# A change to a kernel

A Trainium2 kernel in raw Bass. Each change is traced through the code before it is run; then its result is given, and at the end why.

## The inputs

From the reference program:

~~~python
D_MODEL = 1024
BATCH = 1
SEQ = 1024
DEPTH = 2
DEC_BATCH = 1
DEC_SEQ = 32
PAST_LEN = 256
CHUNK = 64
N_AB_LAYERS = (DEPTH + 1) // 2
N_C_LAYERS = DEPTH // 2
A_WIDTH = D_MODEL // 2
B_WIDTH = D_MODEL // 2
B_GROUPS = 8
B_HEAD_DIM = B_WIDTH // B_GROUPS
GMLP_CHUNK = 128
CONV_A_WIDTH = 31
C_WIDTH = D_MODEL
CONV_C_WIDTH = 3
D_FF = 2816
CONV_F_WIDTH = 3
EPS = 1e-6
kernel_name = "hybrid_streaming_conv_gmlp_encoder_step"
_drawn_inputs = setup_inputs
def setup_inputs(seed: int = 0) -> dict:
    key = jax.random.key(seed)
    ks = jax.random.split(key, 24)
    nrm = jax.random.normal
    f32 = jnp.float32
    d = D_MODEL
    return {
        "x_prompt": nrm(ks[0], (BATCH, SEQ, d), f32),
        "x_sample": nrm(ks[1], (DEC_BATCH, DEC_SEQ, d), f32),
        "state_conv_a": 0.5 * nrm(ks[2], (N_AB_LAYERS, DEC_BATCH, CONV_A_WIDTH - 1, A_WIDTH), f32),
        "state_conv_c": nrm(ks[3], (N_C_LAYERS, DEC_BATCH, CONV_C_WIDTH - 1, C_WIDTH), f32),
        "state_ffn": nrm(ks[4], (DEPTH, DEC_BATCH, CONV_F_WIDTH - 1, D_FF), f32),
        "norm_mix": 1.0 + 0.05 * nrm(ks[5], (DEPTH, d), f32),
        "norm_ffn": 1.0 + 0.05 * nrm(ks[6], (DEPTH, d), f32),
        "norm_final": 1.0 + 0.05 * nrm(ks[7], (d,), f32),
        "w_in_ab": nrm(ks[8], (N_AB_LAYERS, d, 2 * A_WIDTH + 2 * B_WIDTH), f32) * d ** -0.5,
        "conv_a_w": nrm(ks[9], (N_AB_LAYERS, CONV_A_WIDTH, A_WIDTH), f32) * CONV_A_WIDTH ** -0.5,
        "conv_a_b": 0.02 * nrm(ks[10], (N_AB_LAYERS, A_WIDTH), f32),
        "ln_a_g": 1.0 + 0.05 * nrm(ks[11], (N_AB_LAYERS, A_WIDTH), f32),
        "ln_a_b": 0.02 * nrm(ks[12], (N_AB_LAYERS, A_WIDTH), f32),
        "ln_v_g": 1.0 + 0.05 * nrm(ks[13], (N_AB_LAYERS, B_WIDTH), f32),
        "ln_v_b": 0.02 * nrm(ks[14], (N_AB_LAYERS, B_WIDTH), f32),
        "ws_b": nrm(ks[15], (N_AB_LAYERS, B_GROUPS, GMLP_CHUNK, GMLP_CHUNK), f32) * GMLP_CHUNK ** -0.5,
        "bs_b": 1.0 + 0.05 * nrm(ks[16], (N_AB_LAYERS, B_GROUPS, GMLP_CHUNK), f32),
        "w_out_ab": nrm(ks[17], (N_AB_LAYERS, A_WIDTH + B_WIDTH, d), f32) * (A_WIDTH + B_WIDTH) ** -0.5,
        "w_in_c": nrm(ks[18], (N_C_LAYERS, d, 3 * C_WIDTH), f32) * d ** -0.5,
        "conv_c_w": nrm(ks[19], (N_C_LAYERS, CONV_C_WIDTH, C_WIDTH), f32) * CONV_C_WIDTH ** -0.5,
        "w_out_c": nrm(ks[20], (N_C_LAYERS, C_WIDTH, d), f32) * C_WIDTH ** -0.5,
        "w_up": nrm(ks[21], (DEPTH, d, 2 * D_FF), f32) * d ** -0.5,
        "conv_f_w": nrm(ks[22], (DEPTH, CONV_F_WIDTH, D_FF), f32) * CONV_F_WIDTH ** -0.5,
        "w_down": nrm(ks[23], (DEPTH, D_FF, d), f32) * D_FF ** -0.5,
    }
def setup_inputs(seed=0):
    import zlib
    import numpy as np
    out = dict(_drawn_inputs(seed))
    spreads = {}
    factors = {'conv_a_b': 2.819, 'ln_a_b': 5.895, 'ln_v_b': 3.01}
    for name, (base, spread) in spreads.items():
        noise = np.random.default_rng([zlib.crc32(name.encode()), seed]).standard_normal(out[name].shape)
        drawn = base * np.exp(spread * noise) if base else spread * noise
        out[name] = __import__('jax').numpy.asarray(drawn.astype(out[name].dtype))
    for name, factor in factors.items():
        out[name] = (out[name] * factor).astype(out[name].dtype)
    return out
~~~

## The kernel

This version passes the check below. Parts that the changes do not touch are left out, as marked.

~~~python
import numpy as np
import concourse.bass as bass
from concourse import mybir
from contextlib import ExitStack
F32 = mybir.dt.float32
F32R = mybir.dt.float32r
ALU = mybir.AluOpType
ACT = mybir.ActivationFunctionType
P = 128
D = 1024
SEQ = 1024
DEC = 32
DFF = 2816
AW = 512
TAPS_A = 31
EPS = 1e-6
KD = D // P
SAMPLE = SEQ + 2
COLS = 1062
CH = COLS // 3
ROW_TILES = 9
# ... lines 22 to 24 left out
HA = TAPS_A - 1
A_COLS = HA + SEQ + HA + DEC
AO_COLS = A_COLS - HA
AO_SAMPLE = SEQ + HA
POOL_TAPS = 10
DVE_TAPS = TAPS_A - POOL_TAPS
_SIZES = [("gain", 5 * KD), ("conv_a_w", 4 * TAPS_A), ("conv_a_b", 4), ("ln_a_g", 4), ("ln_a_b", 4),
# ... lines 32 to 39 left out
AB_SLABS = 24
JOB_A = [0, 2, 4, 14]
JOB_V = [6, 7, 9, 11]
JOB_VT = [8, 10, 12, 13]
JOB_S = [16, 18, 20, 22]
# ... lines 45 to 51 stand in the diff
C_JOBS = 56
JOB0 = [0, AB_JOBS, AB_JOBS + FF_JOBS, AB_JOBS + FF_JOBS + C_JOBS]
SLAB0 = [0, AB_SLABS, AB_SLABS + FF_SLABS, AB_SLABS + FF_SLABS + C_SLABS]
N_SLABS = AB_SLABS + 2 * FF_SLABS + C_SLABS
N_JOBS = JOB0[3] + FF_JOBS
def _jobs_after_slab():
    after = []
# ... lines 59 to 63 left out
    after += [JOB_DOWN_B + 2 * (s + 1) for s in range(4)]
    after += [JOB_DOWN_A + 2 * (s + 1) for s in range(4)]
# ... lines 66 to 76 left out
def evacuated(job):
    return job + 1 if isinstance(job, int) and job < JOB_V[0] else job - 7
# ... lines 79 to 82 left out
def build(nc, x_in, slabs, consts_in, mix_in, bs_in, lnv_in, y_out, a_state, c_state, f_state, v_out):
    with ExitStack() as ctx:
        def sb(name, cols, dt=F32):
            return ctx.enter_context(nc.sbuf_tensor(name, [P, cols], dt))
        def sem(name):
            return ctx.enter_context(nc.semaphore(name))
# ... lines 89 to 100 left out
        ident = sb("ident", P)
# ... lines 102 to 109 left out
        rstd = sb("rstd", ROW_TILES)
        neg_mean = sb("neg_mean", ROW_TILES)
# ... lines 112 to 116 left out
        psum = ctx.enter_context(nc.psum_tensor("psum", [P, 8, 512], F32))
        def cst(name, at, n=1):
            return const[:, bass.ds(OFF[name] + at, n)]
        x_t = x[:].rearrange("p (m n) -> p m n", m=KD)
        hi_t = xg_hi[:].rearrange("p (m n) -> p m n", m=KD)
# ... lines 122 to 133 left out
        tmp = [work[:, 4 * A_COLS + i * COLS:4 * A_COLS + (i + 1) * COLS] for i in range(2)]
        at = 4 * A_COLS + 2 * COLS
        tap_prod = [sumsq[:, 0:AO_COLS], work[:, at:at + AO_COLS]]
        conv_acc = psum[:, 6:8, :].rearrange("p a b -> p (a b)")
        first_square = [work[:, m * COLS:(m + 1) * COLS] for m in range(KD)]
# ... lines 139 to 150 left out
        x_loaded = [sem(f"x_loaded{m}") for m in range(KD)]
# ... lines 152 to 157 left out
        tile_done = sem("tile_done")
        tile_evacuated = sem("tile_evacuated")
        xg_hi_ready = sem("xg_hi_ready")
        xg_ready = sem("xg_ready")
        square_ready = sem("square_ready")
# ... lines 163 to 176 left out
        glu_written = sem("glu_written")
        a_tap = sem("a_tap")
        a_tap_product = sem("a_tap_product")
        a_pool_sum = sem("a_pool_sum")
        a_conv_done = sem("a_conv_done")
        a_acc_s = sem("a_acc_s")
# ... lines 183 to 185 left out
        ln_spread = sem("ln_spread")
        ln_copied = sem("ln_copied")
# ... lines 188 to 190 left out
        row_stats = sem("row_stats")
# ... lines 192 to 194 left out
        neg_mean_ready = sem("neg_mean_ready")
# ... lines 196 to 206 left out
        def _(sp):
            def load_slab(n, slot):
                sp.dma_start(raw[:, slot * SLAB:(slot + 1) * SLAB],
                             slabs[bass.ds(n, 1), :, :].rearrange("s p n -> p (s n)")).then_inc(raw_loaded[slot], 16)
            def load_slabs(first, end):
                for n in range(first, end):
                    sp.wait_ge(weights_ready, n - 1)
                    load_slab(n, n % 2)
# ... lines 215 to 223 stand in the diff
            load_slabs(2, 4)
            sp.wait_ge(xg_ready, KD)
            sp.wait_ge(squares_summed, sums_before(1))
            sp.dma_start(mix_w, mix_in.rearrange("p (g i) -> p g i", g=8)).then_inc(mix_loaded, 16)
# ... lines 228 to 233 left out
            sp.wait_ge(tile_evacuated, evacuated(JOB_S[3]))
            sp.wait_ge(v_stored, 16)
            sp.wait_ge(a_conv_done, 6)
            load_x(0)
            load_x(1)
# ... lines 239 to 248 left out
            sp.wait_ge(glu_written, 20)
# ... lines 250 to 258 left out
            for m in range(KD):
# ... lines 260 to 263 left out
                sp.dma_start(y_out[m * P:(m + 1) * P, :], x_t[:, m, :]).then_inc(stored, 16)
            sp.wait_ge(stored, 16 * (3 + KD))
        @block.tensor
        def _(pe):
            def split_product(out, w_at, slot, hi, lo, start, stop):
                s = slice(slot * SLAB + w_at * P, slot * SLAB + (w_at + 1) * P)
                nc.tensor.matmul(out, w_hi[:, s], hi, start=start, stop=False)
                nc.tensor.matmul(out, w_hi[:, s], lo, start=False, stop=False)
                return nc.tensor.matmul(out, w_lo[:, s], hi, start=False, stop=stop)
# ... lines 273 to 278 stand in the diff
                        last = split_product(bank(pset, c), k, slot, hi_t[:, k, cols], lo_t[:, k, cols],
                                             k == 0, k == KD - 1)
                return last
            def banks_free(job):
                if isinstance(job, int) and JOB_V[0] <= job - 2 <= JOB_VT[3]:
                    pe.wait_ge(v_evacuated, job - 2 - JOB_V[0] + 1)
                elif not isinstance(job, int) or job >= 2:
                    pe.wait_ge(tile_evacuated, evacuated(job - 2))
            def up_job(job, slab, pset, slot, fresh=None):
                banks_free(job)
                pe.wait_ge(weights_ready, slab + 1)
                if fresh is None:
                    up_part(pset, slot, range(KD)).then_inc(tile_done, 1)
                else:
                    for k in range(KD):
                        pe.wait_ge(xg_ready, KD * fresh + k + 1)
                        last = up_part(pset, slot, [k])
                    last.then_inc(tile_done, 1)
            def down_jobs(job, slab, acts, act0, n_k, pset, slot, between=None):
                pe.wait_ge(weights_ready, slab + 1)
                for m in range(8 // n_k):
                    banks_free(job + m)
                    for k in range(n_k):
# ... lines 302 to 305 left out
                        for c in range(3):
                            cols = slice(c * CH, (c + 1) * CH)
                            last = split_product(bank((pset + m) % 2, c), m * n_k + k, slot,
                                                 ah_t[:, act0 + k, cols], al_t[:, act0 + k, cols],
                                                 k == 0, k == n_k - 1)
                    last.then_inc(tile_done, 1)
            def rms_stats(p, tail):
                pe.wait_ge(squares_summed, sums_before(p + 1))
                if p == 0:
                    nc.tensor.matmul(psum[0:DEC, tail, CH + 20:CH + 21], sumsq[:, SAMPLE:SAMPLE + DEC],
                                     ones[:, 0:1], start=True, stop=True)
                for t in range(ROW_TILES):
                    last = nc.tensor.matmul(psum[:, tail, CH + 2 + t:CH + 3 + t], sumsq[:, t * P:(t + 1) * P],
                                            ones[:, 0:1], start=True, stop=True)
                last.then_inc(stats_ready, 1)
            def rms_spread(p, tail):
                pe.wait_ge(r_col_ready, p + 1)
                for t in range(ROW_TILES):
                    n = min(P, COLS - t * P)
                    out = psum[:, 6 + t // 4, (t % 4) * P:(t % 4 + 1) * P] if t < 8 else \
                        psum[:, tail, CH + 30:CH + 30 + n]
                    last = nc.tensor.matmul(out, r_col[:, t:t + 1].to_broadcast([P, P]), ident[:, 0:n],
                                            start=True, stop=True)
                last.then_inc(r_spread, 1)
# ... lines 330 to 342 stand in the diff
                pe.wait_ge(v_evacuated, JOB_V[c] - JOB_V[0] + 1)
                banks_free(job)
                for t in range(8):
                    nc.tensor.transpose(psum[:, s + t // 4, (t % 4) * P:(t % 4 + 1) * P],
                                        tmp[c % 2][:, t * P:(t + 1) * P], ident[:])
                nc.tensor.transpose(psum[0:DEC, s + 2, 0:P], tmp[c % 2][:, SAMPLE:SAMPLE + DEC],
                                    ident[:]).then_inc(tile_done, 1)
            def mix(c):
# ... lines 351 to 353 left out
                for h in range(2):
# ... lines 355 to 362 left out
                    nc.tensor.matmul(psum[rows, s + 2, 0:DEC], v_rows[0:DEC, 8, 64 * g:64 * g + 64],
                                     mix_w[0:DEC, g, 0:DEC], start=True, stop=True)
                    last = nc.tensor.matmul(psum[rows, s + 2, DEC + P:2 * DEC + P], ones[0:DEC, :],
                                            mix_w[0:DEC, g, 0:DEC], start=True, stop=True)
                last.then_inc(tile_done, 1)
            def a_rows(t):
                if t == 0:
                    pe.wait_ge(a_conv_done, 8)
                if t >= 2:
                    pe.wait_ge(row_stats, ROW_TILES + t - 1)
                n = P if t < 8 else DEC
                at_col = t * P if t < 8 else AO_SAMPLE
                for c in range(4):
# ... lines 376 to 400 stand in the diff
            for q in range(4):
                up_job(2 + q, 2 + q, q % 2, q % 2)
            up_job(6, 6, 0, 0)
            up_job(7, 7, 1, 1)
# ... lines 405 to 412 left out
            pe.wait_ge(v_ready, ROW_TILES)
            pe.wait_ge(mask_set, 1)
            for c in range(4):
                mix(c)
                up_job(JOB_S[c] + 1, 12 + c, 1, c % 2)
# ... lines 418 to 424 stand in the diff
                job, slab, act = JOB0[p], SLAB0[p], ACT0[p]
                s0 = job % 2
                phase_start(p)
                up_job(job + 2, slab + 2, s0, 0)
                up_job(job + 3, slab + 3, 1 - s0, 1)
                with pe.Fori(0, (FF_BLOCKS - 1) // 2) as i:
                    for q in range(2):
                        j = i * 24 + (job + 4 + 12 * q)
                        s = i * 12 + (slab + 4 + 6 * q)
# ... lines 434 to 437 left out
                j, s = job + FF_JOBS - 8, slab + FF_SLABS - 2
# ... lines 439 to 442 left out
            for half in range(2):
                job, slab = JOB0[2] + 28 * half, SLAB0[2] + 16 * half
# ... lines 445 to 455 left out
        def _(pool):
            nc.gpsimd.memset(ident[:], 0.0).then_inc(consts_made, 1)
# ... lines 458 to 470 left out
            def pool_taps(c, first, end):
                for i in range(first, end):
# ... lines 473 to 475 left out
                    if i == 1:
                        if c >= 2:
                            pool.wait_ge(a_conv_done, 2 * (c - 1))
# ... lines 479 to 482 left out
                    nc.gpsimd.tensor_tensor(pool_sum[c % 2], a, tap_prod[(POOL_TAPS * c + i) % 2],
                                            ALU.add).then_inc(a_pool_sum, 1)
            def row_rstd(n):
                pool.wait_ge(var_ready, n)
                nc.gpsimd.tensor_tensor(rstd[:], var_eps[:], minus_half[:], ALU.pow).then_inc(rstd_ready, 1)
            split_lo(0, 0)
            split_lo(1, 1)
            for m in (1, 2, 3):
                pool.wait_ge(square_ready, m + 1)
                if m > 1:
                    pool.wait_ge(early_sum, m - 1)
                nc.gpsimd.tensor_tensor(sumsq[:, 0:COLS], first_square[0] if m == 1 else sumsq[:, 0:COLS],
                                        first_square[m], ALU.add).then_inc(early_sum, 1)
            r_of_frames(0)
            split_lo(2, 0)
            for slot in range(2, 19):
                split_lo(slot + 1, (slot + 1) % 2)
                for c, first, end in A_PLAN.get(slot, ()):
# ... lines 501 to 507 stand in the diff
                split_lo(i * 2 + 21, 1)
                split_lo(i * 2 + 22, 0)
            split_lo(25, 1)
            for p in (1, 2, 3):
# ... lines 512 to 518 left out
            for n, m in enumerate(POOL_Y):
                pool.wait_ge(x_scaled, n + 1)
                pool.wait_ge(r_ready, 10)
                nc.gpsimd.tensor_tensor(x_t[:, m, :], x_t[:, m, :], r_rows[:], ALU.mult).then_inc(y_ready_pool, 1)
        @block.scalar
        def _(act):
            def split_hi(n, slot, after):
                act.wait_ge(raw_loaded[slot], n * 8 + (16 - 8 * slot))
                if after is not None:
                    act.wait_ge(tile_done, after)
                s = slice(slot * SLAB, (slot + 1) * SLAB)
                nc.scalar.activation(w_hi[:, s], raw[:, s], ACT.Copy).then_inc(weights_hi, 1)
# ... lines 531 to 547 stand in the diff
                        act.wait_ge(squares_summed, sums_before(p) + m - 2)
                    out = square[m % 2]
                nc.scalar.activation(out, x_t[:, m, :], ACT.Square).then_inc(square_ready, 1)
                if p == 4 and m in POOL_Y:
                    act.wait_ge(square_ready, KD * p + m + 1)
                    nc.scalar.activation(x_t[:, m, :], x_t[:, m, :], ACT.Identity,
                                         scale=cst("gain", p * KD + m)).then_inc(x_scaled, 1)
            def hidden_hi(a, par, slot):
                act.wait_ge(product_done, a + 1)
                nc.scalar.activation(ah_t[:, slot, :], prod[par], ACT.Copy).then_inc(act_hi_ready, 1)
# ... lines 558 to 560 left out
            def tap_products(c, first, end):
                for i in range(first, end):
                    if i == 0:
                        act.wait_ge(glu_written, 4 * (c + 2))
                    n = POOL_TAPS - 1
                    used = n * c - 1 if i == 0 else n * c if i == 1 else n * c + max(1, i - 2)
                    if used > 0:
                        act.wait_ge(a_pool_sum, used)
                    k = DVE_TAPS + i
                    nc.scalar.activation(tap_prod[(POOL_TAPS * c + i) % 2], a_in[c][:, k:k + AO_COLS], ACT.Identity,
                                         scale=cst("conv_a_w", c * TAPS_A + k)).then_inc(a_tap_product, 1)
# ... lines 572 to 584 stand in the diff
                act.wait_ge(tile_done, job + 1)
                if c == 0:
                    act.wait_ge(glu_written, 16)
                if c >= 2:
                    act.wait_ge(tile_done, JOB_VT[c - 2] + 1)
                nc.scalar.activation(tmp[c % 2].rearrange("p (c n) -> p c n", c=3),
                                     psum[:, 3 * (job % 2):3 * (job % 2) + 3, 0:CH],
                                     ACT.Copy).then_inc(v_evacuated, 1)
            def v_rows_out_of_psum(c):
                job = JOB_VT[c]
                s = 3 * (job % 2)
                act.wait_ge(tile_done, job + 1)
                nc.scalar.activation(v_rows[:, 0:8, c * P:(c + 1) * P],
                                     psum[:, s:s + 2, :].rearrange("p a (b f) -> p (a b) f", f=P), ACT.Copy)
                nc.scalar.activation(v_rows[0:DEC, 8, c * P:(c + 1) * P], psum[0:DEC, s + 2, 0:P],
                                     ACT.Copy).then_inc(v_evacuated, 1)
            def v_norm():
                act.wait_ge(neg_mean_ready, 1)
                for t in reversed(range(ROW_TILES)):
                    n = P if t < 8 else DEC
                    nc.scalar.activation(v_rows[0:n, t, :], v_rows[0:n, t, :], ACT.Identity,
                                         scale=rstd[0:n, t:t + 1],
                                         bias=neg_mean[0:n, t:t + 1]).then_inc(v_ready, 1)
# ... lines 608 to 628 stand in the diff
                if slot in (13, 14, 15, 16):
                    b_hi(slot - 13)
                for c, first, end in A_PLAN.get(slot, ()):
# ... lines 632 to 646 stand in the diff
                                     ACT.Copy).then_inc(act_hi_ready, 1)
            for s in range(4):
                hi(21 + s)
                for m in (2 * s, 2 * s + 1):
                    make_xg(1, m, JOB_DOWN_A + m)
            def last_down(p, job, slab):
                hi(slab + 1)
                for m in range(4):
                    make_xg(p + 1, m, job + m)
                hi(slab + 2)
                for m in range(4, 8):
                    make_xg(p + 1, m, job + m)
            def ffn(p):
                job, slab, a0, t0 = JOB0[p], SLAB0[p], ACT0[p], CONV0[p]
# ... lines 661 to 678 left out
            for half in range(2):
                job, slab, a0 = JOB0[2] + 28 * half, SLAB0[2] + 16 * half, ACT0[2] + 4 * half
# ... lines 681 to 694 left out
        def _(dve):
# ... lines 696 to 699 left out
            def times_r(job, pset, out):
                dve.wait_ge(tile_done, job + 1)
                dve.tensor_tensor(cols3(out), tile3(pset), r_3, ALU.mult).then_inc(tile_evacuated, 1)
            def sum_squares(p, m):
                dve.wait_ge(square_ready, KD * p + m + 1)
# ... lines 705 to 710 left out
                dve.scalar_tensor_tensor(lo_t[:, m, :], x_t[:, m, :], cst("gain", p * KD + m),
                                         hi_t[:, m, :].bitcast(F32), ALU.mult,
                                         ALU.subtract).then_inc(xg_ready, 1)
            def clear_pad():
                dve.memset(sumsq[:, COLS:ROW_TILES * P], 0.0).then_inc(pad_cleared, 1)
            def add_down(job, pset, m, loaded=None):
                if loaded is not None:
                    dve.wait_ge(x_loaded[m], loaded)
                dve.wait_ge(tile_done, job + 1)
                dve.wait_ge(tile_evacuated, evacuated(job - 1))
                dve.tensor_tensor(cols3(x_t[:, m, :]), tile3(pset), cols3(x_t[:, m, :]),
                                  ALU.add).then_inc(tile_evacuated, 1)
# ... lines 723 to 734 left out
            def rms(p, tail):
                dve.wait_ge(stats_ready, p + 1)
                dve.tensor_scalar(mean_sq[:], psum[:, tail, CH + 2:CH + 2 + ROW_TILES], 1.0 / D, EPS, ALU.mult,
                                  ALU.add).then_inc(mean_sq_ready, 1)
                dve.wait_ge(r_spread, p + 1)
                dve.tensor_copy(r_rows[:, 0:1024], psum[:, 6:8, :].rearrange("p a b -> p (a b)")).then_inc(r_ready, 1)
                dve.tensor_copy(r_rows[:, 1024:COLS],
                                psum[:, tail, CH + 30:CH + 30 + COLS - 1024]).then_inc(r_ready, 1)
                dve.wait_ge(r_ready, 2 * (p + 1))
            def conv3(t, par, w_at, w_name, state_at, state_name, new, new_at):
                g = conv_in[par]
                last_frames = g[:, 992:1060].rearrange("p (a b) -> p a b", b=34)[:, :, 32:34]
                dve.tensor_scalar(new[:, bass.ds(new_at, 4)].rearrange("p (a b) -> p a b", a=2), last_frames,
                                  1.0, None, ALU.mult).then_inc(state_saved, 1)
                dve.tensor_scalar(g[:, SAMPLE:SAMPLE + 2], cst(state_name, state_at, 2), 1.0, None,
                                  ALU.mult).then_inc(history_set, 1)
                dve.wait_ge(history_set, t + 1)
                dve.tensor_scalar(conv_out[par], g[:, 0:COLS], cst(w_name, w_at), None,
                                  ALU.mult).then_inc(conv_tap, 1)
                for k in (1, 2):
                    dve.wait_ge(conv_tap, t * 3 + k)
                    dve.scalar_tensor_tensor(conv_out[par], g[:, k:k + COLS], cst(w_name, w_at + k), conv_out[par],
                                             ALU.mult, ALU.add).then_inc(conv_tap, 1)
# ... lines 758 to 767 left out
            for m in range(5, KD):
                dve.wait_ge(square_ready, m + 1)
                if m > 5:
                    dve.wait_ge(squares_summed, m - 5)
                dve.tensor_tensor(first_square[4], first_square[4], first_square[m],
                                  ALU.add).then_inc(squares_summed, 1)
            dve.wait_ge(squares_summed, 3)
            dve.wait_ge(early_sum, 3)
            dve.tensor_tensor(sumsq[:, 0:COLS], sumsq[:, 0:COLS], first_square[4],
                              ALU.add).then_inc(squares_summed, 1)
            dve.wait_ge(squares_summed, sums_before(1))
            for c in range(4):
                dve.memset(a_in[c][:, 0:HA], 0.0).then_inc(glu_written, 1)
# ... lines 781 to 806 stand in the diff
                    part = pool_sum[c % 2]
# ... lines 808 to 813 stand in the diff
                dve.tensor_tensor(a[:, HA:HA + SEQ], tmp[0][:, 0:SEQ], tmp[1][:, 0:SEQ],
                                  ALU.mult).then_inc(glu_written, 1)
                dve.tensor_tensor(a[:, A_COLS - DEC:A_COLS], tmp[0][:, SAMPLE:SAMPLE + DEC],
                                  tmp[1][:, SAMPLE:SAMPLE + DEC], ALU.mult).then_inc(glu_written, 1)
                dve.tensor_copy(a[:, HA + SEQ:HA + SEQ + HA], cst("state_a", c * HA, HA)).then_inc(glu_written, 1)
                dve.wait_ge(glu_written, 4 + 4 * c + 3)
                last_frames = a[:, 992:A_COLS].rearrange("p (a b) -> p a b", b=62)[:, :, 32:62]
                dve.tensor_copy(new_a[:, c * 2 * HA:(c + 1) * 2 * HA].rearrange("p (a b) -> p a b", a=2),
                                last_frames).then_inc(glu_written, 1)
            mv_t = mv[:].rearrange("p (t s) -> p t s", s=2)
            def row_moment(seen, t, rows):
                n = P if t < 8 else DEC
                dve.bn_stats(bn[0:n, 6 * t:6 * t + 6], rows).then_inc(row_stats, 1)
                dve.wait_ge(row_stats, seen + 1)
                dve.bn_aggr(mv[0:n, 2 * t:2 * t + 2], bn[0:n, 6 * t:6 * t + 6]).then_inc(row_moments, 1)
            def neg_mean_rstd(n):
                dve.wait_ge(rstd_ready, n)
                dve.scalar_tensor_tensor(neg_mean[:], mv_t[:, :, 0], -1.0, rstd[:], ALU.mult,
                                         ALU.mult).then_inc(neg_mean_ready, 1)
            def v_statistics():
# ... lines 834 to 837 left out
                dve.wait_ge(row_moments, ROW_TILES)
                dve.scalar_tensor_tensor(var_eps[:, 0:8], mean_sq[:, 0:8], EPS, mv_t[:, 0:8, 1], ALU.mult, ALU.add)
                dve.scalar_tensor_tensor(var_eps[0:DEC, 8:9], mean_sq_s[0:DEC, :], EPS, mv_t[0:DEC, 8:9, 1],
                                         ALU.mult, ALU.add).then_inc(var_ready, 1)
            def v_sample():
                dve.wait_ge(v_ready, ROW_TILES)
                dve.wait_ge(mix_loaded, 48)
                dve.tensor_tensor(lnv_g, lnv_g, v_rows[0:DEC, 8, :], ALU.mult).then_inc(v_sample_ready, 1)
                dve.wait_ge(v_sample_ready, 1)
                dve.tensor_tensor(lnv_g, lnv_g, lnv_b, ALU.add).then_inc(v_sample_ready, 1)
            def mixed(c):
                s = 3 * (JOB_S[c] % 2)
                g, b = cst("ln_v_g", c), cst("ln_v_b", c)
                dve.wait_ge(tile_done, JOB_S[c] + 1)
                dve.scalar_tensor_tensor(mix_bias[:, 0:P], psum[:, s + 2, DEC:DEC + P], b, mix_b[:, c, :],
                                         ALU.mult, ALU.add).then_inc(mix_bias_ready, 1)
                dve.scalar_tensor_tensor(mix_bias[:, P:P + DEC], psum[:, s + 2, DEC + P:2 * DEC + P], b,
                                         mix_b[:, c, 0:DEC], ALU.mult, ALU.add).then_inc(mix_bias_ready, 1)
                dve.wait_ge(mix_bias_ready, 2 * (c + 1))
                dve.scalar_tensor_tensor(tmp[1][:, 0:SEQ].rearrange("p (n i) -> p n i", i=P),
                                         psum[:, s:s + 2, :].rearrange("p a (b i) -> p (a b) i", i=P), g,
                                         mix_bias[:, 0:P].rearrange("p (a i) -> p a i", a=1).to_broadcast([P, 8, P]),
                                         ALU.mult, ALU.add)
                dve.scalar_tensor_tensor(tmp[1][:, SAMPLE:SAMPLE + DEC], psum[:, s + 2, 0:DEC], g,
                                         mix_bias[:, P:P + DEC], ALU.mult, ALU.add).then_inc(tile_evacuated, 1)
            def gated_b(c):
                job = JOB_S[c] + 1
                times_r(job, job % 2, tmp[0])
                dve.wait_ge(tile_evacuated, evacuated(job))
                dve.tensor_tensor(tmp[0], tmp[0], tmp[1], ALU.mult).then_inc(product_done, 1)
            def b_low(c):
# ... lines 869 to 901 stand in the diff
                dve.wait_ge(a_rows_ready, t + 1)
                row_moment(ROW_TILES + t, t, psum[0:P if t < 8 else DEC, 6 + t % 2, :])
                if t in (3, 7):
                    m = ROWS_FROM + t // 4
# ... lines 906 to 917 stand in the diff
            def a_low(c):
                dve.wait_ge(act_hi_ready, 4 + c + 1)
                dve.tensor_tensor(al_t[:, c, 0:SEQ], a_out[c][:, 0:SEQ], ah_t[:, c, 0:SEQ].bitcast(F32),
# ... lines 921 to 932 stand in the diff
                    dve.memset(g[:, 0:2], 0.0)
            def gate_tile(l, job, pset, t, f, par):
                times_r(job, pset, conv_in[par][:, 2:])
                dve.wait_ge(tile_evacuated, evacuated(job))
                at_f = f + l * FF_TILES
                conv3(t, par, at_f * 3, "conv_f_w", at_f * 2, "state_f", new_f, at_f * 4)
            def up_tile(job, pset, s, par):
                times_r(job, pset, prod[par])
                dve.wait_ge(tile_evacuated, evacuated(job))
                dve.wait_ge(silu_done, s + 1)
                dve.tensor_tensor(prod[par], prod[par], factor[par], ALU.mult).then_inc(product_done, 1)
# ... lines 944 to 975 left out
            def c_tile(job, c):
# ... lines 977 to 980 left out
                dve.wait_ge(tile_evacuated, evacuated(job + 1))
                dve.tensor_tensor(conv_in[par][:, 2:], factor[par], prod[par], ALU.mult).then_inc(factor_ready, 1)
# ... lines 983 to 985 left out
                dve.wait_ge(tile_evacuated, evacuated(job + 2))
                dve.wait_ge(conv_tap, 3 * (CONV0[p] + c + 1))
                dve.tensor_tensor(prod[par], prod[par], conv_out[par], ALU.mult).then_inc(product_done, 1)
            for half in range(2):
# ... lines 990 to 995 left out
                for m in range(KD):
                    add_down(job + 12 + m, (s0 + m) % 2, m)
                    if m == 0:
                        hidden_lo(ACT0[p] + 4 * half + 3, 1, 3)
                if half == 0:
                    for m in range(KD):
                        add_down(job + 20 + m, (s0 + m) % 2, m)
                else:
                    last_down(p, job + 20, s0)
            ffn(3)
            rms(4, 0)
            for m in (m for m in range(KD) if m not in POOL_Y):
# ... lines 1008 to 1016 stand in the diff
        lead = a.reshape(-1, a.shape[-1] // P, P)
        return lead.transpose(2, 1, 0).reshape(P, -1)
    i = {k: np.asarray(v) for k, v in inputs.items()}
    xt = np.zeros((D, COLS), np.float32)
    xt[:, 0:SEQ] = i["x_prompt"][0].T
# ... lines 1022 to 1097 left out
~~~

## The check

Each version is built for the chip and then run in the instruction-level simulator with its race detector on. The run must end, and the outputs must be finite and agree with the reference within bounds. A version can fail by a data race, a semaphore race, a deadlock, NaN or inf, wrong values, a read of memory that it has not written, or a refusal by the build. The simulator fills memory that was never written with NaN and refuses most reads of bytes that still belong to an earlier tile. The race detector takes semaphore waits and drains, with what follows from them, as order. Queue order serves between TensorE's matmuls and transposes, except in the row-tile case below; on another engine it does not order a compute instruction's write after an earlier compute instruction's read, whatever the distance. It also counts as data races, when nothing orders them, two engines on one PSUM bank and 32-partition quadrant, reads included; two matmuls from different row tiles of one tiling mode into one bank and quadrant; and two Pool instructions in which different Q7 cores both read or both write the same 16 partitions, the cores being counted from each operand's start partition. A wait on an engine's compute instruction covers its earlier compute instructions. Most reads of SBUF or PSUM bytes last written under another tensor's name are refused, padding included.

## Change 1, to the kernel above

~~~diff
--- before.py
+++ after.py
@@ -45,7 +45,8 @@
 JOB_DOWN_B = 24
 JOB_DOWN_A = 32
 AB_JOBS = 40
-ROWS_FROM = 4
+ROWS_FROM = 2
+SPREAD_STEP = 13
 FF_SLABS = 6 * FF_BLOCKS
 FF_JOBS = 12 * FF_BLOCKS
 C_SLABS = 32
@@ -215,9 +216,8 @@
             def load_x(m):
                 sp.dma_start(x_t[:, m, :], x_in[m * P:(m + 1) * P, :]).then_inc(x_loaded[m], 16)
             load_slab(0, 0)
-            load_x(0)
             sp.dma_start(const[:], consts_in).then_inc(const_loaded, 16)
-            for m in range(1, KD):
+            for m in range(KD):
                 load_x(m)
                 if m == 2:
                     load_slab(1, 1)
@@ -273,6 +273,7 @@
             def bank(pset, c):
                 return psum[:, 3 * pset + c, 0:CH]
             def up_part(pset, slot, ks):
+                last = None
                 for k in ks:
                     for c in range(3):
                         cols = slice(c * CH, (c + 1) * CH)
@@ -330,13 +331,15 @@
             def phase_start(p):
                 job, slab = JOB0[p], SLAB0[p]
                 a, b = job % 2, (job + 1) % 2
+                early, late = (4, 7) if p == 0 else (0, 5)
                 up_job(job, slab, a, slab % 2, fresh=p)
-                rms_stats(p, 3 * a)
                 banks_free(job + 1)
                 pe.wait_ge(weights_ready, slab + 2)
-                up_part(b, (slab + 1) % 2, range(0, 5))
+                up_part(b, (slab + 1) % 2, range(0, early))
+                rms_stats(p, 3 * a)
+                up_part(b, (slab + 1) % 2, range(early, late))
                 rms_spread(p, 3 * a)
-                up_part(b, (slab + 1) % 2, range(5, KD)).then_inc(tile_done, 1)
+                up_part(b, (slab + 1) % 2, range(late, KD)).then_inc(tile_done, 1)
             def turn_v(c):
                 job = JOB_VT[c]
                 s = 3 * (job % 2)
@@ -376,25 +379,31 @@
                     last = nc.tensor.transpose(psum[0:n, 6 + t % 2, c * P:(c + 1) * P],
                                                a_out[c][:, at_col:at_col + n], ident[:])
                 last.then_inc(a_rows_ready, 1)
-            def spread_ln(job):
-                pe.wait_ge(neg_mean_ready, 2)
-                pe.wait_ge(row_stats, 2 * ROW_TILES)
-                pe.wait_ge(tile_evacuated, evacuated(job))
-                for col, b0, tail in ((rstd, 6, 0), (neg_mean, 0, DEC)):
-                    for t in range(ROW_TILES):
-                        k = P if t < 8 else DEC
-                        out = psum[:, b0 + t // 4, (t % 4) * P:(t % 4 + 1) * P] if t < 8 else \
-                            psum[:, 2, tail:tail + DEC]
-                        last = nc.tensor.matmul(out, col[0:k, t:t + 1].to_broadcast([k, P]), ident[0:k, 0:k],
-                                                start=True, stop=True)
-                    last.then_inc(ln_spread, 1)
+            def spread_ln(n, col, job):
+                b0 = 3 * ((job - 1) % 2)
+                pe.wait_ge(tile_evacuated, evacuated(job - 1))
+                if n == 0:
+                    pe.wait_ge(neg_mean_ready, 2)
+                    pe.wait_ge(row_stats, 2 * ROW_TILES)
+                else:
+                    pe.wait_ge(ln_copied, 1)
+                for t in range(ROW_TILES):
+                    k = P if t < 8 else DEC
+                    out = psum[:, 6 + t // 4, (t % 4) * P:(t % 4 + 1) * P] if t < 8 else \
+                        psum[:, b0, CH + 2:CH + 2 + DEC]
+                    last = nc.tensor.matmul(out, col[0:k, t:t + 1].to_broadcast([k, P]), ident[0:k, 0:k],
+                                            start=True, stop=True)
+                last.then_inc(ln_spread, 1)
             def a_statistics(first):
                 def between(m, k):
                     step = 4 * (first + m - ROWS_FROM) + k
                     if 0 <= step < ROW_TILES:
                         a_rows(step)
-                    if step == 13:
-                        spread_ln(JOB_DOWN_B + 6)
+                    for n, col in enumerate((rstd, neg_mean)):
+                        if step == SPREAD_STEP + 4 * n:
+                            spread_ln(n, col, JOB_DOWN_B + first + m)
+                        if step == SPREAD_STEP + 4 * n + 3:
+                            pe.wait_ge(ln_copied, n + 1)
                 return between
             pe.wait_ge(consts_made, 4)
             phase_start(0)
@@ -418,7 +427,6 @@
             for s in range(4):
                 down_jobs(JOB_DOWN_B + 2 * s, 16 + s, 0 if s == 0 else None, 0, 4, 0, s % 2,
                           between=a_statistics(2 * s))
-            pe.wait_ge(ln_copied, 2)
             for s in range(4):
                 down_jobs(JOB_DOWN_A + 2 * s, 20 + s, 4 if s == 0 else None, 0, 4, 0, s % 2)
             def ffn(p):
@@ -501,7 +509,7 @@
                     pool_taps(c, first, end)
                 if slot == 10:
                     row_rstd(1)
-                if slot == 16 + (ROWS_FROM + 2) // 2 - 1:
+                if slot == 16 + (ROWS_FROM + 2) // 2:
                     row_rstd(2)
             split_lo(20, 0)
             with pool.Fori(0, 2) as i:
@@ -531,17 +539,14 @@
             def hi(n):
                 if n < N_SLABS:
                     split_hi(n, n % 2, AFTER[n - 2] if n >= 2 else None)
-            def make_xg(p, m, job=None):
-                if job is None:
-                    act.wait_ge(x_loaded[m], 16)
-                else:
-                    act.wait_ge(tile_evacuated, evacuated(job))
+            def xg_high(p, m):
+                nc.scalar.activation(hi_t[:, m, :], x_t[:, m, :], ACT.Identity,
+                                     scale=cst("gain", p * KD + m)).then_inc(xg_hi_ready, 1)
+            def make_xg(p, m, job):
+                act.wait_ge(tile_evacuated, evacuated(job))
                 if p < 4:
-                    nc.scalar.activation(hi_t[:, m, :], x_t[:, m, :], ACT.Identity,
-                                         scale=cst("gain", p * KD + m)).then_inc(xg_hi_ready, 1)
-                if p == 0:
-                    out = first_square[m]
-                elif m == 0:
+                    xg_high(p, m)
+                if m == 0:
                     out = sumsq[:, 0:COLS]
                 else:
                     if m >= 3:
@@ -572,13 +577,22 @@
             def sigmoid_gate(c):
                 act.wait_ge(tile_evacuated, evacuated(JOB_A[c] + 1))
                 nc.scalar.activation(tmp[1], tmp[1], ACT.Sigmoid).then_inc(sigmoid_done, 1)
+            def first_squares(*tiles):
+                for m in tiles:
+                    nc.scalar.activation(first_square[m], x_t[:, m, :], ACT.Square).then_inc(square_ready, 1)
+            hi(0)
             act.wait_ge(const_loaded, 16)
-            hi(0)
-            make_xg(0, 0)
-            make_xg(0, 1)
-            hi(1)
-            for m in range(2, KD):
-                make_xg(0, m)
+            for m in range(KD):
+                act.wait_ge(x_loaded[m], 16)
+                xg_high(0, m)
+                if m == 0:
+                    first_squares(0)
+                if m == 2:
+                    first_squares(1)
+                    hi(1)
+                if m == 3:
+                    first_squares(2)
+            first_squares(*range(3, KD))
             hi(2)
             def v_out_of_psum(c):
                 job = JOB_V[c]
@@ -608,21 +622,17 @@
             def b_hi(c):
                 act.wait_ge(product_done, c + 1)
                 nc.scalar.activation(ah_t[:, c, :], tmp[0], ACT.Copy).then_inc(act_hi_ready, 1)
-            for slot in range(2, 20):
+            for slot in range(2, 19):
+                if slot in (7, 8, 9, 10):
+                    v_out_of_psum(slot - 7)
+                if slot == 10:
+                    v_rows_out_of_psum(2)
                 hi(slot + 1)
                 if slot in (2, 4, 6):
                     sigmoid_gate(slot // 2 - 1)
-                if slot == 7:
-                    v_out_of_psum(0)
-                if slot == 8:
-                    v_out_of_psum(1)
-                    v_rows_out_of_psum(0)
-                if slot == 9:
-                    v_out_of_psum(2)
-                    v_rows_out_of_psum(1)
+                if slot in (8, 9):
+                    v_rows_out_of_psum(slot - 8)
                 if slot == 10:
-                    v_out_of_psum(3)
-                    v_rows_out_of_psum(2)
                     v_rows_out_of_psum(3)
                 if slot == 12:
                     sigmoid_gate(3)
@@ -632,15 +642,21 @@
                     tap_products(c, first, end)
                 if slot == 10:
                     v_norm()
-            for n, (dst, b0, tail) in enumerate(((tap_prod[0], 6, 0), (tap_prod[1], 0, DEC))):
-                act.wait_ge(ln_spread, 2)
-                nc.scalar.activation(dst[:, 0:SEQ], psum[:, b0:b0 + 2, :].rearrange("p a b -> p (a b)"), ACT.Copy)
-                nc.scalar.activation(dst[:, AO_SAMPLE:AO_SAMPLE + DEC], psum[:, 2, tail:tail + DEC],
+            def ln_out_of_psum(n, b0):
+                dst = tap_prod[n]
+                act.wait_ge(ln_spread, n + 1)
+                nc.scalar.activation(dst[:, 0:SEQ], psum[:, 6:8, :].rearrange("p a b -> p (a b)"), ACT.Copy)
+                nc.scalar.activation(dst[:, AO_SAMPLE:AO_SAMPLE + DEC], psum[:, b0, CH + 2:CH + 2 + DEC],
                                      ACT.Copy).then_inc(ln_copied, 1)
+            ln_out_of_psum(0, 0)
+            hi(20)
+            ln_out_of_psum(1, 3)
             for c in range(4):
                 act.wait_ge(a_normed, c + 1)
                 nc.scalar.activation(a_out[c], a_out[c], ACT.Silu, scale=cst("ln_a_g", c),
                                      bias=cst("ln_a_b", c)).then_inc(product_done, 1)
+            act.wait_ge(tile_done, JOB_DOWN_A)
+            for c in range(4):
                 act.wait_ge(product_done, 4 + c + 1)
                 nc.scalar.activation(ah_t[:, c, 0:SEQ], a_out[c][:, 0:SEQ], ACT.Copy)
                 nc.scalar.activation(ah_t[:, c, SAMPLE:SAMPLE + DEC], a_out[c][:, AO_SAMPLE:AO_SAMPLE + DEC],
@@ -781,26 +797,24 @@
             dve.wait_ge(stats_ready, 1)
             dve.tensor_scalar(mean_sq_s[0:DEC, :], psum[0:DEC, 0, CH + 20:CH + 21], 1.0 / D, EPS, ALU.mult, ALU.add)
             rms(0, 0)
-            taps_done = [0, 0, 0, 0]
-            def taps(c, upto):
+            def tap(c, k):
                 acc_s = conv_s[:, c * DEC:(c + 1) * DEC]
-                for k in range(taps_done[c], min(upto, DVE_TAPS)):
+                if k < DVE_TAPS:
                     w = cst("conv_a_w", c * TAPS_A + k)
                     src, src_s = a_in[c][:, k:k + SEQ], a_in[c][:, AO_SAMPLE + k:AO_SAMPLE + k + DEC]
-                    if k == 0:
-                        dve.wait_ge(glu_written, 4 * (c + 2))
-                        if c:
-                            dve.wait_ge(a_conv_done, 2 * c)
-                        b = cst("conv_a_b", c)
-                        dve.tensor_scalar(conv_acc, src, w, b, ALU.mult, ALU.add).then_inc(a_tap, 1)
-                        dve.tensor_scalar(acc_s, src_s, w, b, ALU.mult, ALU.add).then_inc(a_acc_s, 1)
-                    else:
-                        dve.wait_ge(a_tap, DVE_TAPS * c + k)
-                        dve.scalar_tensor_tensor(conv_acc, src, w, conv_acc, ALU.mult, ALU.add).then_inc(a_tap, 1)
-                        dve.wait_ge(a_acc_s, DVE_TAPS * c + k)
-                        dve.scalar_tensor_tensor(acc_s, src_s, w, acc_s, ALU.mult, ALU.add).then_inc(a_acc_s, 1)
-                taps_done[c] = min(upto, DVE_TAPS)
-                if upto > DVE_TAPS:
+                if k == 0:
+                    dve.wait_ge(glu_written, 4 * (c + 2))
+                    if c:
+                        dve.wait_ge(a_conv_done, 2 * c)
+                    b = cst("conv_a_b", c)
+                    dve.tensor_scalar(conv_acc, src, w, b, ALU.mult, ALU.add).then_inc(a_tap, 1)
+                    dve.tensor_scalar(acc_s, src_s, w, b, ALU.mult, ALU.add).then_inc(a_acc_s, 1)
+                elif k < DVE_TAPS:
+                    dve.wait_ge(a_tap, DVE_TAPS * c + k)
+                    dve.scalar_tensor_tensor(conv_acc, src, w, conv_acc, ALU.mult, ALU.add).then_inc(a_tap, 1)
+                    dve.wait_ge(a_acc_s, DVE_TAPS * c + k)
+                    dve.scalar_tensor_tensor(acc_s, src_s, w, acc_s, ALU.mult, ALU.add).then_inc(a_acc_s, 1)
+                else:
                     dve.wait_ge(a_tap, DVE_TAPS * (c + 1))
                     dve.wait_ge(a_acc_s, DVE_TAPS * (c + 1))
                     dve.wait_ge(a_pool_sum, (POOL_TAPS - 1) * (c + 1))
@@ -808,6 +822,9 @@
                     dve.tensor_tensor(a_out[c][:, 0:SEQ], conv_acc, part[:, 0:SEQ], ALU.add).then_inc(a_conv_done, 1)
                     dve.tensor_tensor(a_out[c][:, AO_SAMPLE:AO_SAMPLE + DEC], acc_s,
                                       part[:, AO_SAMPLE:AO_SAMPLE + DEC], ALU.add).then_inc(a_conv_done, 1)
+            def taps(first, end):
+                for step in range(first, end):
+                    tap(step // (DVE_TAPS + 1), step % (DVE_TAPS + 1))
             def glu(c):
                 a = a_in[c]
                 dve.wait_ge(sigmoid_done, c + 1)
@@ -869,33 +886,43 @@
                 dve.wait_ge(act_hi_ready, c + 1)
                 dve.tensor_tensor(al_t[:, c, :], tmp[0], ah_t[:, c, :].bitcast(F32),
                                   ALU.subtract).then_inc(act_ready, 1)
-            all_taps = DVE_TAPS + 1
-            for c in range(3):
-                times_r(2 * c, 0, tmp[0])
-                if c:
-                    taps(c - 1, 9)
-                times_r(2 * c + 1, 1, tmp[1])
-                if c:
-                    taps(c - 1, 11)
-                glu(c)
-                taps(c - 1, all_taps) if c else None
-                taps(c, 3)
+            times_r(0, 0, tmp[0])
+            times_r(1, 1, tmp[1])
+            glu(0)
+            taps(0, 3)
+            times_r(2, 0, tmp[0])
+            taps(3, 9)
+            times_r(3, 1, tmp[1])
+            taps(9, 11)
+            glu(1)
+            taps(11, 14)
+            times_r(4, 0, tmp[0])
+            taps(14, 20)
+            times_r(5, 1, tmp[1])
+            taps(20, 22)
+            glu(2)
             dve.wait_ge(mix_loaded, 48)
             dve.memset(mix_w[64:P, :, 0:64], 0.0).then_inc(mask_set, 1)
-            taps(2, 18)
+            taps(22, 51)
             v_statistics()
-            taps(2, 19)
+            taps(51, 53)
             neg_mean_rstd(1)
-            taps(2, all_taps)
             times_r(14, 0, tmp[0])
+            taps(53, 58)
             v_sample()
             times_r(15, 1, tmp[1])
+            taps(58, 60)
             glu(3)
+            step = 60
             for c in range(4):
                 mixed(c)
-                taps(3, [6, 12, 17, all_taps][c])
+                taps(step, step + 6)
                 gated_b(c)
+                if c < 3:
+                    taps(step + 6, step + 7)
                 b_low(c)
+                step += 7
+            taps(step - 1, 4 * (DVE_TAPS + 1))
             for m in range(ROWS_FROM):
                 add_down(JOB_DOWN_B + m, m % 2, m, loaded=32)
             for t in range(ROW_TILES):
@@ -906,12 +933,11 @@
                     add_down(JOB_DOWN_B + m, m % 2, m, loaded=32)
             dve.wait_ge(row_moments, 2 * ROW_TILES)
             dve.tensor_scalar(var_eps[:], mv_t[:, :, 1], EPS, None, ALU.add).then_inc(var_ready, 1)
-            add_down(JOB_DOWN_B + 6, 0, 6, loaded=32)
             neg_mean_rstd(2)
-            add_down(JOB_DOWN_B + 7, 1, 7, loaded=32)
-            def a_norm(c):
+            def a_scale(c):
                 dve.wait_ge(ln_copied, 1)
                 dve.tensor_tensor(a_out[c], a_out[c], tap_prod[0], ALU.mult).then_inc(a_scaled, 1)
+            def a_shift(c):
                 dve.wait_ge(a_scaled, c + 1)
                 dve.wait_ge(ln_copied, 2)
                 dve.tensor_tensor(a_out[c], a_out[c], tap_prod[1], ALU.add).then_inc(a_normed, 1)
@@ -921,12 +947,18 @@
                                   ALU.subtract)
                 dve.tensor_tensor(al_t[:, c, SAMPLE:SAMPLE + DEC], a_out[c][:, AO_SAMPLE:AO_SAMPLE + DEC],
                                   ah_t[:, c, SAMPLE:SAMPLE + DEC].bitcast(F32), ALU.subtract).then_inc(act_ready, 1)
-            a_norm(0)
-            a_norm(1)
+            add_down(JOB_DOWN_B + 4, 0, 4, loaded=32)
+            add_down(JOB_DOWN_B + 5, 1, 5, loaded=32)
+            a_scale(0)
+            a_scale(1)
+            a_scale(2)
+            add_down(JOB_DOWN_B + 6, 0, 6, loaded=32)
+            a_scale(3)
+            for c in range(4):
+                a_shift(c)
+            add_down(JOB_DOWN_B + 7, 1, 7, loaded=32)
             for c in range(4):
                 a_low(c)
-                if c < 2:
-                    a_norm(c + 2)
             last_down(0, JOB_DOWN_A, 0)
             def clear_history():
                 for g in conv_in:
@@ -1008,9 +1040,9 @@
                 dve.scalar_tensor_tensor(x_t[:, m, :], x_t[:, m, :], cst("gain", 4 * KD + m), r_rows[:],
                                          ALU.mult, ALU.mult).then_inc(y_ready, 1)
 POOL_Y = [3, 6]
-A_PLAN = {2: [(0, 0, 3)], 3: [(0, 3, 6)], 4: [(0, 6, 9)], 5: [(0, 9, 10), (1, 0, 2)], 6: [(1, 2, 5)],
-          7: [(1, 5, 8)], 8: [(1, 8, 10), (2, 0, 1)], 9: [(2, 1, 4)], 10: [(2, 4, 7)], 11: [(2, 7, 10)],
-          12: [(3, 0, 2)], 13: [(3, 2, 5)], 14: [(3, 5, 8)], 15: [(3, 8, 10)]}
+A_PLAN = {2: [(0, 0, 3)], 3: [(0, 3, 6)], 4: [(0, 6, 9)], 5: [(0, 9, 10), (1, 0, 3)], 6: [(1, 3, 6)],
+          7: [(1, 6, 9)], 8: [(1, 9, 10), (2, 0, 3)], 9: [(2, 3, 6)], 10: [(2, 6, 8)], 11: [(2, 8, 10)],
+          12: [(3, 0, 3)], 13: [(3, 3, 6)], 14: [(3, 6, 9)], 15: [(3, 9, 10)]}
 def _pack(inputs):
     def cols(a):
         a = np.asarray(a)
~~~

### Trace

1. Hunks in order.
- Constants: `ROWS_FROM` 4 to 2, new `SPREAD_STEP = 13`.
- SP: `const` is loaded before all x tiles.
- PE: `last = None` in `up_part`; `phase_start` moves `rms_stats` behind the weight wait and varies the split; `spread_ln` is cut into two passes over banks 6, 7 and a tail in bank 0 or 3, with `ln_copied` waits inside `a_statistics`; the old `ln_copied` wait goes.
- Pool: the formula for the slot of `row_rstd(2)`, which stays 18.
- ACT: a new prologue (`xg_high`, `first_squares`), a new order of the v evacuations, loop to slot 18, `ln_out_of_psum`, `hi(20)` between the copies, a `tile_done` wait before `ah_t`.
- DVE: taps flattened into 88 steps, `a_norm` split into `a_scale`/`a_shift`, `add_down` calls moved.
- `A_PLAN` redistributed.

2. Prologue. `hi(0)` needs only `raw_loaded[0]`; `const_loaded` is awaited before the first `xg_high`. `hi(1)` comes at m = 2, after x_loaded[2], and SP issues `load_slab(1, 1)` at its own m = 2, so no cycle forms. Squares come out as 0; 1; 2; 3..7, so `square_ready` m + 1 still means tile m. Each square follows the wait on its own x tile. The DVE lines before `for m in range(5, KD)` are left out.

3. `phase_start`, p = 0: job 0 in banks 0-2; then k = 0..3 of job 1 in banks 3-5; stats into bank 0, columns 356 on; k = 4..6; spread; k = 7. Could the stats disturb job 0? Its group is complete, and `first_mm` clears bits, not data, as the Trainium skill's PSUM page states. DVE reads bank 0 only after `stats_ready`. The spread waits for `r_col_ready`, so DVE's read of the stats precedes it. For p >= 1, `early` is 0: the first `up_part` returns None and nobody calls `then_inc` on it.

4. Does moving the weight wait before the stats close a cycle? Pool at p = 0 runs `split_lo(0, 0)`, `split_lo(1, 1)` before `r_of_frames(0)`. At p = 1, slab 25 is needed and `split_lo(25, 1)` stands before `for p in (1, 2, 3)`. The Pool lines inside that loop and ACT's `ffn` body are left out; nothing printed shows a dependence of those splits on the stats.

5. v order. PE waits by job number on `v_evacuated` (V0=1, V1=2, VT0=3, V2=4, VT1=5, V3=6, VT2=7, VT3=8). ACT issues: slot 7 V0; slot 8 V1, VT0; slot 9 V2, VT1; slot 10 V3, VT2, then `hi(11)`, VT3. The order matches. Can a v wait ahead of `hi(slot+1)` starve PE? V0 (job 6) uses slab 6, made in slot 5; job 9 takes slab 8, made in slot 7; job 11 takes slab 9, made in slot 8. Nothing needs the delayed `hi`. V0 also waits for `glu_written` 16, that is glu(2), whose sigmoid is in slot 6, already past.

6. Tap plan. Slot 5 now has c = 1, i = 0..2: i = 2 waits for `a_pool_sum` 9 + 1 = 10, the first Pool sum of c = 1, which Pool makes in its slot 5 after `split_lo(6)`, whose `hi(6)` precedes these products. Slot 8, c = 2, i = 2 waits for 19; Pool's i = 1 there waits for `a_conv_done` 2, given by step 21, before glu(2). That needs only c = 0's ten taps, from slots 2..5. Slot 12, c = 3, i = 2 waits for 28; Pool needs `a_conv_done` 4, given by step 43, inside `taps(22, 51)`. Step 43 needs 18 sums, completed by slot 8. The plan and Pool use the same slots.

7. DVE steps. Channel = step // 22. The runs are 0-3-9-11-14-20-22-51-53-58-60, then 60-66, 66; 67-73, 73; 74-80, 80; 81-87; final `taps(87, 88)`. All 88 are issued once, in order. Step 65 needs 27 sums (slot 11). Step 66 waits for `glu_written` 20 (glu(3) already issued) and `a_conv_done` 6. Step 87 needs 36 sums: ACT slot 15, behind b_hi(2), which needs gated_b(2), earlier on DVE. No cycle.

8. Is `tmp[0]` rewritten while `b_low` still reads it on DVE? Queue order would not serve. `mixed(c+1)` waits for `mix_bias_ready` from instructions issued after `b_low(c)`, and that covers it. `tmp[1]` is written after the same wait, which also covers gated_b's read.

9. Row statistics. a_rows 0-3 run in job 26, 4-7 in job 27, 8 in job 28. DVE does row 3, add_down(26), row 7, add_down(27), row 8. a_rows(8) waits for `row_stats` 16, six rows past row 0, and bank 6's row 6 has been read. Job 28 needs the evacuation of 26, job 29 that of 27; both come before row 8 is awaited or right behind row 7. Banks 6, 7 are free of `conv_acc` by `a_conv_done` 8.

10. First spread: step 13 = 4·3 + 1, tile 5, job 29, k = 1. b0 = 3·(28 % 2) = 0; it waits for evacuated(28) = 21, `neg_mean_ready` 2 and `row_stats` 18. DVE gives `neg_mean_rstd(2)`, then add_down(28), needing job 28 only. `row_rstd(2)` is at slot 16 + 2 = 18, behind split_lo(19); hi(19) needs the jobs to 27. Closed. Job 29 accumulates in banks 3-5.

11. Does job 30 write bank 0 while ACT copies the tail? Step 16 is job 30, k = 0, and waits for `ln_copied` 1. The exact call site of `between` is left out; the hook is per (m, k). ACT reads `ln_out_of_psum(0, 0)`: the same bank 0, 356..387. DVE's add_down(29) reads banks 3-5 meanwhile.

12. Second spread: step 17, job 30, k = 1, b0 = 3·(29 % 2) = 3, after evacuated(29) and `ln_copied` 1, so banks 6, 7 are no longer read. DVE issues add_down(29) before `a_scale(0)`, so the evacuation arrives. ACT copies from bank 3; step 20 (job 31, k = 0) waits for `ln_copied` 2. Between the copies `hi(20)` waits for `tile_done` 30, job 29, reached after the first spread alone. Its slab comes after `weights_ready` 19, earlier. Job 31 uses slab 19, from slot 18.

13. Tail of DVE: a_scale(0..2) need `ln_copied` 1; add_down(30) needs job 30; the shifts need `ln_copied` 2; add_down(31) needs job 31, which needs none of the shifts. `a_scale` rewrites a_out after PE's transposes, ordered through `ln_spread` 1. `a_shift(c)` waits for `a_scaled`.

14. The early normalisation could overwrite `ah_t` slots 0..3 while job 31 reads them. `act.wait_ge(tile_done, JOB_DOWN_A)` is 32, all eight B jobs, and `al_t` follows through `act_hi_ready`. The removed `ln_copied` wait is replaced by step 20's. The gap columns 1024..1053 of `tap_prod` hold earlier products under the same tensor names, so they are written.

15. Weighing: every traced wait is met by an earlier producer and every bank sharing is separated. The riskiest access is the LN tail in bank 0 or 3, closed by `pe.wait_ge(ln_copied, n + 1)` three steps later. The left-out `ffn` and Pool lines are the remaining uncertainty. The forecast is a pass.

Verdict before the run: it passes the check (chance of passing: 85 in 100).

### Result

The version passed the check.

## Why change 1 passed

A near version failed with a data race:

~~~text
PsumBankConflict: PSUM bank conflict (core 0): PE WRITE(psum) and the earlier DVE READ(psum) both use PSUM bank 0, partitions 0-31, and nothing orders them: the earlier instruction is DVE instruction #300 and engine PE is only synchronized with DVE instructions through #299.
Prior Instruction I-9356 : DVE TensorTensor wait:S[tile_evacuated]>=20 out=[dt.float32@x_set+4248:[[8496, 128], [1, 1062]]] in=[dt.float32@psum_set:[[4096, 128], [512, 3], [1, 354]], dt.float32@x_set+4248:[[8496, 128], [1, 1062]]] op=AluOpType.add  update:S[tile_evacuated]++1
[cut]
~~~

From that version to this one:

~~~diff
--- before.py
+++ after.py
@@ -380,5 +380,7 @@
                                                a_out[c][:, at_col:at_col + n], ident[:])
                 last.then_inc(a_rows_ready, 1)
-            def spread_ln(n, col, b0):
+            def spread_ln(n, col, job):
+                b0 = 3 * ((job - 1) % 2)
+                pe.wait_ge(tile_evacuated, evacuated(job - 1))
                 if n == 0:
                     pe.wait_ge(neg_mean_ready, 2)
@@ -398,8 +400,9 @@
                     if 0 <= step < ROW_TILES:
                         a_rows(step)
-                    if step == SPREAD_STEP:
-                        spread_ln(0, rstd, 0)
-                    if step == SPREAD_STEP + 4:
-                        spread_ln(1, neg_mean, 3)
+                    for n, col in enumerate((rstd, neg_mean)):
+                        if step == SPREAD_STEP + 4 * n:
+                            spread_ln(n, col, JOB_DOWN_B + first + m)
+                        if step == SPREAD_STEP + 4 * n + 3:
+                            pe.wait_ge(ln_copied, n + 1)
                 return between
             pe.wait_ge(consts_made, 4)
~~~

The weakest place is the first `spread_ln` pass. With `SPREAD_STEP = 13` it runs inside job 29 (4·(5 − 2) + 1), which accumulates in banks 3-5. Its ninth matmul writes the tail `psum[:, b0, CH + 2:CH + 2 + DEC]` into bank 0, which holds job 28's result until DVE's `add_down` has read it.

The line that keeps this right is `pe.wait_ge(tile_evacuated, evacuated(job - 1))`: `evacuated(28)` is 21, the increment of that very read. No other wait covers it in time: job 29's `banks_free` asks only for `evacuated(27)`, 20, and `neg_mean_ready` 2 is raised by `neg_mean_rstd(2)`, which DVE issues before `add_down(JOB_DOWN_B + 4, ...)`.

The near version called `spread_ln(0, rstd, 0)` without that wait. Its message names I-9356, a DVE add waiting for `tile_evacuated` >= 20 with output at `x_set+4248`, which is 4·1062, tile 4, job 28. PE was synchronized only through DVE #299, and the read is #300. The PE write is not named; likely it is the tail matmul. The deciding rule is the check's and the PSUM page's: two engines on one bank and quadrant need an order, even at disjoint columns.

On the other side, `pe.wait_ge(ln_copied, n + 1)` holds jobs 30 and 31 until ACT has copied the tails.

On a chip. No chip run of this version is shown, and a pass in the simulator leaves that open.

The trace in hindsight. The forecast was right. Step 10 decided it: it put the first spread in job 29, set b0 to 0 and gave the wait on evacuated(28) = 21, the exact read that the near version left unordered. Steps 11 and 12 close the later reuse of banks 0 and 3 through `ln_copied`. Step 11 rested on the left-out call site of `between`, step 5 on left-out slab numbers for jobs 9 and 11, and steps 3 and 4 partly on left-out Pool, DVE and ACT lines; the pass settles these doubts for the simulator only. The last step named the `ln_copied` line as the closing one; the near run shows that the `tile_evacuated` wait is needed too.

To carry over. When a matmul that parks a small result in the spare columns of a PSUM bank is moved into another job, check that TensorE waits for the evacuation of the tile last held in that bank, not merely for an earlier instruction of the reading engine, unless that engine reads the tile only after it has waited for the parked matmul. Check also that the next job into that bank waits for the copy out.
